# A change to a kernel

A Trainium2 kernel in Tile. Each change is traced through the code before it is run; then its result is given, and at the end why.

## The inputs

From the reference program:

~~~python
D_MODEL = 1024
BATCH = 1
SEQ = 256
DEPTH = 1
CONV_WIDTH = D_MODEL
CONV_K = 3
SSM_EXPAND = 2
D_INNER = SSM_EXPAND * D_MODEL
SSM_HEAD_DIM = 64
SSM_HEADS = D_INNER // SSM_HEAD_DIM
SSM_GROUPS = 4
SSM_STATE = 128
SSM_CONV_K = 4
SSM_CHUNK = 256
D_XBC = D_INNER + 2 * SSM_GROUPS * SSM_STATE
N_EXPERTS = 32
TOP_K = 4
D_FF = D_MODEL
SWIGLU_LIMIT = 7.0
SWIGLU_ALPHA = 1.702
MOE_BLOCK = 256
EPS = 1e-6
N_MOD = 6
IN_SIZES = (CONV_WIDTH, CONV_WIDTH, CONV_WIDTH, D_INNER, D_XBC, SSM_HEADS, D_MODEL, D_MODEL)
IN_SPLITS = tuple(int(s) for s in np.cumsum(IN_SIZES)[:-1])
D_IN_PROJ = int(sum(IN_SIZES))
kernel_name = 'hybrid_shortconv_ssd_moe_adaln'
_drawn_inputs = setup_inputs
def setup_inputs(seed: int = 0) -> dict:
    key = jax.random.key(seed)
    k = jax.random.split(key, 24)
    n = lambda kk, shape, s: jax.random.normal(kk, shape, jnp.float32) * s
    dt0 = jnp.exp(jax.random.uniform(k[8], (DEPTH, SSM_HEADS), jnp.float32,
                                     np.log(1e-3), np.log(1e-1)))
    return {
        'x': n(k[0], (BATCH, SEQ, D_MODEL), 1.0),
        'c': n(k[1], (BATCH, D_MODEL), 1.0),
        'w_ada': n(k[2], (DEPTH, D_MODEL, N_MOD * D_MODEL), 0.5 * D_MODEL ** -0.5),
        'b_ada': n(k[3], (DEPTH, N_MOD * D_MODEL), 0.02),
        'g_mix': 1.0 + n(k[4], (DEPTH, D_MODEL), 0.05),
        'w_in': n(k[5], (DEPTH, D_MODEL, D_IN_PROJ), D_MODEL ** -0.5),
        'w_sconv': n(k[6], (DEPTH, CONV_K, CONV_WIDTH), CONV_K ** -0.5),
        'w_sconv_out': n(k[7], (DEPTH, CONV_WIDTH, D_MODEL), CONV_WIDTH ** -0.5),
        'w_ssm_conv': n(k[9], (DEPTH, SSM_CONV_K, D_XBC), SSM_CONV_K ** -0.5),
        'b_ssm_conv': n(k[10], (DEPTH, D_XBC), 0.02),
        'dt_bias': dt0 + jnp.log(-jnp.expm1(-dt0)),
        'a_log': jnp.log(jax.random.uniform(k[11], (DEPTH, SSM_HEADS), jnp.float32, 1.0, 16.0)),
        'd_skip': 1.0 + n(k[12], (DEPTH, SSM_HEADS), 0.05),
        'g_ssm_norm': 1.0 + n(k[13], (DEPTH, D_INNER), 0.05),
        'w_ssm_out': n(k[14], (DEPTH, D_INNER, D_MODEL), D_INNER ** -0.5),
        'w_o': n(k[15], (DEPTH, D_MODEL, D_MODEL), D_MODEL ** -0.5),
        'g_ffn': 1.0 + n(k[16], (DEPTH, D_MODEL), 0.05),
        'w_router': n(k[17], (DEPTH, D_MODEL, N_EXPERTS), D_MODEL ** -0.5),
        'b_router': n(k[18], (DEPTH, N_EXPERTS), 0.01),
        'w_gu': n(k[19], (DEPTH, N_EXPERTS, D_MODEL, 2 * D_FF), D_MODEL ** -0.5),
        'b_gu': n(k[20], (DEPTH, N_EXPERTS, 2 * D_FF), 0.02),
        'w_down': n(k[21], (DEPTH, N_EXPERTS, D_FF, D_MODEL), D_FF ** -0.5),
        'b_down': n(k[22], (DEPTH, N_EXPERTS, D_MODEL), 0.02),
        'g_final': 1.0 + n(k[23], (D_MODEL,), 0.05),
    }
def setup_inputs(seed=0):
    import zlib
    import numpy as np
    out = dict(_drawn_inputs(seed))
    spreads = {}
    factors = {'b_ssm_conv': 8.0,
     'd_skip': 7.838,
     'g_ssm_norm': 4.299,
     'b_router': 14.235,
     'b_gu': 8.0,
     'b_down': 21.494}
    for name, (base, spread) in spreads.items():
        noise = np.random.default_rng([zlib.crc32(name.encode()), seed]).standard_normal(out[name].shape)
        drawn = base * np.exp(spread * noise) if base else spread * noise
        out[name] = __import__('jax').numpy.asarray(drawn.astype(out[name].dtype))
    for name, factor in factors.items():
        out[name] = (out[name] * factor).astype(out[name].dtype)
    return out
~~~

## The kernel

This version passes the check below. Parts that the changes do not touch are left out, as marked.

~~~python
from contextlib import ExitStack
import concourse.bass as bass
import concourse.tile as tile
from concourse import mybir
from concourse.masks import make_identity
from concourse._compat import with_exitstack
F32 = mybir.dt.float32
F32R = mybir.dt.float32r
I32 = mybir.dt.int32
AF = mybir.ActivationFunctionType
ALU = mybir.AluOpType
PSUM = bass.MemoryType.PSUM
P = 128
D = 1024
T = 256
NE = 32
NH = 32
EPS = 1e-6
ARENA_KB = 57.5
CAP = 64
XCAP = 32
LIMIT = 7.0
IF_ENGINES = (mybir.EngineType.PE, mybir.EngineType.Activation, mybir.EngineType.DVE)
MANUAL = IF_ENGINES + (mybir.EngineType.Pool,)
def rows_bcast(ap_1d, n):
    return bass.AP(tensor=ap_1d.tensor, offset=ap_1d.offset, ap=[[0, P], [1, n]])
@with_exitstack
def hybrid_block(ctx: ExitStack, tc: tile.TileContext, x, c, w_ada, b_ada, g_mix, w_main, w_dt,
# ... lines 29 to 33 left out
    const = ctx.enter_context(tc.tile_pool(name="const", bufs=1))
    arena_pool = ctx.enter_context(tc.tile_pool(name="arena_pool", bufs=1))
    dram = ctx.enter_context(tc.tile_pool(name="dram", bufs=1, space=bass.MemoryType.DRAM))
    arena = arena_pool.tile([P, int(ARENA_KB * 256)], F32, name="arena")
    slot_pool = ctx.enter_context(tc.tile_pool(name="slot_pool", bufs=1, reuse_waits="tile"))
    def slot(i, nm, dt=F32):
        return slot_pool.tile([P, 4096], dt, tag=f"s{i}", name=nm)
    def at(kb, shape, base=None):
        n = 1
        for d in shape[1:]:
            n *= d
        o = int(kb * 256)
        v = (arena if base is None else base)[:shape[0], o:o + n]
        if len(shape) == 3:
            v = v.rearrange("p (a b) -> p a b", b=shape[2])
        elif len(shape) == 4:
            v = v.rearrange("p (a b c) -> p a b c", b=shape[2], c=shape[3])
        elif len(shape) == 6:
            v = v.rearrange("p (a b c d e) -> p a b c d e", b=shape[2], c=shape[3], d=shape[4],
                            e=shape[5])
        return v
    ring_pos = [0]
    def wload(src):
        t = at(8 * (ring_pos[0] % 3), [P, 2, D])
        ring_pos[0] += 1
        nc.sync.dma_start(t, src)
        return t
    eslots = (8, 9, 4, 5, 6, 3, 7, 0, 1, None)
    ering = {}
    eloaded = {}
    epos = [0]
    def eissue(n):
        while epos[0] < n:
            j = epos[0]
            e, i = j // 6 % NE, j % 6
            r = j % len(eslots)
            if r not in ering:
                ering[r] = at(0, [P, 4096]) if eslots[r] is None else slot(eslots[r], f"ring{r}")
            if i < 4:
                src = w_gu[0, e].rearrange("(p k) n -> p k n", k=8)[:, 2 * i:2 * i + 2]
            else:
                src = w_down[0, e].rearrange("(h p q) n -> h p q n", h=2, q=4)[i - 4]
            t = ering[r].rearrange("p (a b) -> p a b", b=2048 if i < 4 else D)
            nc.sync.dma_start(t, src)
            eloaded[j] = t
            epos[0] += 1
    ident = const.tile([P, P], F32, name="ident")
# ... lines 81 to 84 left out
    misc = slot_pool.tile([P, 640], F32R, tag="misc", name="misc")
# ... lines 86 to 93 left out
    slot_id = const.tile([P, T], F32, name="slot_id")
# ... lines 95 to 97 left out
    nwt = const.tile([P, 4, 2], F32, name="nwt")
    def rsqrt_mean(dst, src, n):
        w = dst.shape[-1]
        h, a, b = (nwt[:, i, 0:w] for i in range(3))
        bits = b.bitcast(I32)
        nc.vector.tensor_scalar(b, src, 1.0 / n, EPS, op0=ALU.mult, op1=ALU.add)
        nc.vector.tensor_scalar(h, b, -0.5, None, op0=ALU.mult)
        nc.vector.tensor_scalar(bits, bits, 1, None, op0=ALU.logical_shift_right)
        nc.vector.tensor_scalar(dst.bitcast(I32), bits, -1.0, float(0x5F3759DF), op0=ALU.mult,
                                op1=ALU.add)
        for _ in range(3):
            nc.vector.tensor_tensor(a, dst, dst, op=ALU.mult)
            nc.vector.tensor_tensor(a, a, h, op=ALU.mult)
            nc.vector.scalar_tensor_tensor(dst, a, 1.5, dst, op0=ALU.add, op1=ALU.mult)
    mixer = ExitStack()
    ps = mixer.enter_context(tc.tile_pool(name="ps", bufs=2, space=PSUM, reuse_waits="tile"))
    def pmm(nm, shape=(P, 2, T)):
        return ps.tile(list(shape), F32, tag="mm", name=nm, bufs=3)
    def paux(nm, shape):
        return ps.tile(list(shape), F32, tag="aux", name=nm)
    def ptr(nm, shape):
        return ps.tile(list(shape), F32, tag="tr", name=nm, bufs=3)
    def split(src, hi, lo, lo_engine):
        nc.scalar.activation(hi, src, AF.Copy)
        lo_engine.tensor_tensor(lo, src, hi, op=ALU.subtract)
    def mm3(dst, w, x, first, last):
        nc.tensor.matmul(dst, w[0], x[0], start=first, stop=False)
        nc.tensor.matmul(dst, w[0], x[1], start=False, stop=False)
        nc.tensor.matmul(dst, w[1], x[0], start=False, stop=last)
    parts = [slot(i, f"parts{i}", F32R) for i in range(2)]
    halves = []
    units = []
    used = [0]
    raws = {}
    def add_weight(load, engines):
        for a, engine in enumerate(engines):
            halves.append((len(raws), load, a, engine, None))
        raws[len(raws)] = None
    def presplit(n):
        while len(units) < min(n, len(halves)):
            j = len(units)
            i, load, a, engine, unit = halves[j]
            if raws[i] is None:
                raws[i] = load()
            src = raws[i][:, a]
            if engine is None:
                units.append(src)
                continue
            t, o = unit() if unit else (parts[j % 4 // 2], 8 * (j % 2))
            hi, lo = at(o, [P, D], t), at(o + 4, [P, D], t)
            split(src, hi, lo, engine)
            units.append((hi, lo))
    def take():
        j = used[0]
        used[0] += 1
        presplit(j + 4)
        return units[j]
    v1 = at(35, [120, P])
    v2 = at(35.5, [96, P])
    C0, BA0, GM0, SW0, CB0, GN0, GF0 = 0, 8, 40, 48, 72, 96, 112
    nc.sync.dma_start(v1[C0:C0 + 8], c.rearrange("o (r p) -> (o r) p", p=P))
    nc.sync.dma_start(v1[BA0:BA0 + 32], b_ada[:, 2048:6144].rearrange("o (r p) -> (o r) p", p=P))
    nc.sync.dma_start(v1[GM0:GM0 + 8], g_mix.rearrange("o (r p) -> (o r) p", p=P))
# ... lines 161 to 168 left out
    for tb in range(2):
# ... lines 170 to 175 left out
    dtb = const.tile([NH, 1], F32, name="dtb")
    nc.scalar.dma_start(dtb, dt_bias.rearrange("o h -> h o"))
    alog = const.tile([NH, 1], F32, name="alog")
# ... lines 179 to 181 left out
    def load_ada(i):
        return wload(w_ada[0, P * i:P * i + P, 0:2048].rearrange("p (a n) -> p a n", a=2))
# ... lines 184 to 191 left out
    TMP = 51.03125
# ... lines 193 to 199 left out
    xss = const.tile([P, 2], F32, name="xss")
    rs = const.tile([P, 2], F32, name="rs")
    for tb in range(2):
        nc.scalar.activation(xn[:, tb], x_t[:, tb], AF.Square, accum_out=xss[:, tb:tb + 1])
    rsqrt_mean(rs, xss, D)
    for tb in range(2):
        nc.vector.tensor_scalar(xn[:, tb], x_t[:, tb], rs[:, tb:tb + 1], None, op0=ALU.mult)
    def ada_mm(pm, i, w):
        for r in range(4):
            nc.tensor.matmul(pm[32 * r:32 * r + 32], cond[:, i:i + 1].to_broadcast([P, 32]),
                             w[:, r // 2, 512 * (r % 2):512 * (r % 2) + 512],
                             start=(i == 0), stop=(i == 7))
# ... lines 212 to 230 left out
    rcol = const.tile([P, 4, 8], F32, name="rcol")
    slot_bc = slot(4, "slot_bc")
    rrow = at(14, [8, P], slot_bc)
    mod_d = dram.tile([4, D], F32, name="mod_d")
    row_loaded = {}
    def load_row(n):
        if n < 32 and n not in row_loaded:
            r, k = n // 8, n % 8
            row_loaded[n] = at(4 + 4 * (n % 3), [P, D], row_ebuf)
            nc.sync.dma_start(row_loaded[n],
                              w_ada[0, P * k:P * k + P, 2048 + D * r:3072 + D * r])
    def row_step(n):
        r, k = n // 8, n % 8
        col = cond[:, k:k + 1]
        if k == 0:
            nc.vector.tensor_scalar(row_acc, row_loaded[n], col, None, op0=ALU.mult)
        else:
            nc.vector.scalar_tensor_tensor(row_acc, row_loaded[n], col, row_acc,
                                           op0=ALU.mult, op1=ALU.add)
        load_row(n + 3)
        if k < 7:
            return
        def total():
            pr = paux(f"pr{r}", [P, 8])
            for j in range(8):
                nc.tensor.matmul(pr[:, j:j + 1], row_acc[:, P * j:P * j + P], ones[:, 0:1],
                                 start=True, stop=True)
            rc = rcol[:, r]
            nc.vector.tensor_tensor(rc, pr, v1t[:, BA0 + 8 * r:BA0 + 8 * r + 8], op=ALU.add)
            if r == 2:
                nc.vector.scalar_tensor_tensor(rc, rc, 1.0, v1t[:, GF0:GF0 + 8], op0=ALU.add,
                                               op1=ALU.mult)
            later.append(turn)
        def turn():
            pt = ptr(f"prt{r}", [8, P])
            nc.tensor.transpose(pt, rcol[:, r], ident)
            nc.vector.tensor_copy(rrow, pt)
            nc.gpsimd.dma_start(mod_d[r].rearrange("(j p) -> j p", p=P), rrow)
        later.append(total)
    def mod_rows(r):
        src = mod_d[r]
        return bass.AP(tensor=src.tensor, offset=src.offset, ap=[[0, P], [1, D]])
    row_next = [0]
    def rows_here(n):
        rows_at[len(items) - 1] = list(range(row_next[0], row_next[0] + n))
        row_next[0] += n
    def add(load, engines, run):
        add_weight(load, engines)
        items.append(run)
    def main(j):
        return lambda: wload(w_main[j].rearrange("p a k n -> p a (k n)"))
    POOL2 = (nc.gpsimd, nc.gpsimd)
    MIXED = (nc.gpsimd, nc.vector)
    slot_xs = slot(6, "slot_xs")
    slot_h = slot(3, "slot_h", F32R)
    hT_hi = at(0, [P, 8, T], slot_h)
    hT_lo = at(8, [P, 8, T], slot_h)
    hT_f = at(0, [P, 8, T], slot_xs)
    def make_h():
        for kp in range(4):
            xp = pmm(f"xp{kp}") if kp < 3 else paux(f"xp{kp}", [P, 2, T])
            for a in range(2):
                for tb in range(2):
                    k = 2 * kp + a
                    nc.tensor.transpose(xp[:, a, tb * P:tb * P + P], xn[:, tb, k * P:k * P + P],
                                        ident)
            for a in range(2):
                k = 2 * kp + a
                nc.scalar.activation(hT_hi[:, k], xp[:, a], AF.Identity,
                                     bias=mflat[:, k:k + 1], scale=gsc[:, k:k + 1])
                nc.vector.tensor_scalar(hT_f[:, k], xp[:, a], gsc[:, k:k + 1], mflat[:, k:k + 1],
                                        op0=ALU.mult, op1=ALU.add)
                eng = nc.gpsimd if a == 0 else nc.vector
                eng.tensor_tensor(hT_lo[:, k], hT_f[:, k], hT_hi[:, k], op=ALU.subtract)
    def proj(dst, w, x, first=True, last=True):
        for k in range(8):
            sl = slice(P * k, P * k + P)
            mm3(dst, (w[0][:, sl], w[1][:, sl]), (x[0][:, k], x[1][:, k]),
                first and k == 0, last and k == 7)
    hx = (hT_hi, hT_lo)
    def proj_pair(pm, x=hx, between=None):
        for a in range(2):
            proj(pm[:, a], take(), x)
            if a == 0 and between:
                between()
    acum = at(34, [NH, T])
    dtx, dz, du, dl, dc, dtv = (at(28 + i, [NH, T]) for i in range(6))
    def run_dt():
# ... lines 319 to 325 left out
        na = const.tile([NH, 1], F32, name="na")
# ... lines 327 to 341 left out
    def turn_dt():
        dac_p = ptr("dac_p", [P, 4, NH])
        for tb in range(2):
            nc.tensor.transpose(dac_p[:, tb], acum[:, tb * P:tb * P + P], ident[:NH, :NH])
            nc.tensor.transpose(dac_p[:, 2 + tb], dtv[:, tb * P:tb * P + P], ident[:NH, :NH])
        nc.vector.tensor_copy(dac, dac_p)
    def load_dt():
        t = at(8 * (ring_pos[0] % 3), [P, 2, D])
        ring_pos[0] += 1
        nc.sync.dma_start(t[:, 0], w_dt.rearrange("p k n -> p (k n)"))
        return t
# ... lines 353 to 370 left out
        def finish():
            for a in range(2):
                nc.scalar.activation(dsts[a], ts[a], AF.Silu,
                                     bias=v1t[:, CB0 + ch + a:CB0 + ch + a + 1])
# ... lines 375 to 381 left out
        def run_xs(i=i):
            conv_pair(i, [xs[:, i], xs[:, i + 1]])
            if i == 0:
                turn_dt()
# ... lines 386 to 390 left out
    def cb_group(g):
        pcb = paux(f"pcb{g}", [P, 384])
        nc.tensor.matmul(pcb[:, 0:256], bcx[:, g, 0:P], bcx[:, 4 + g], start=True, stop=True)
        nc.tensor.matmul(pcb[:, 256:384], bcx[:, g, P:T], bcx[:, 4 + g, P:T], start=True, stop=True)
        nc.vector.tensor_tensor(cbm[:, g, 0:P], pcb[:, 0:P], upper, op=ALU.mult)
        nc.vector.tensor_copy(cbm[:, g, P:256], pcb[:, P:256])
        nc.vector.tensor_tensor(cbm[:, g, 256:384], pcb[:, 256:384], upper, op=ALU.mult)
    def xs_tok(i):
        pt = ptr(f"xst{i}", [P, 2, 2, P])
        for a in range(2):
            for tb in range(2):
                nc.tensor.transpose(pt[:, tb, a], xs[:, i + a, tb * P:tb * P + P], ident)
        nc.vector.tensor_tensor(
            xst[:, :, P * i:P * i + 256].rearrange("p t (h c) -> p t h c", c=64),
            pt.rearrange("p t a (h c) -> p t (a h) c", c=64),
            dac[:, 2:4, 2 * i:2 * i + 4].unsqueeze(3).to_broadcast([P, 2, 4, 64]), op=ALU.mult)
    for j in range(8):
        i = 2 * j
        def run_z(i=i):
            pm = pmm(f"pz{i}")
            proj_pair(pm)
            nc.scalar.activation(yz[:, i:i + 2], pm, AF.Silu)
            xs_tok(i)
            if i % 4 == 2:
                cb_group(i // 4)
# ... lines 416 to 435 left out
    sq = at(0, [P, 4, T], slot_bc)
    gn_r = const.tile([P, 4, 2], F32, name="gn_r")
# ... lines 438 to 440 left out
        py = ptr(f"py{hp}", [P, T])
# ... lines 442 to 456 left out
        for tb in range(2):
# ... lines 458 to 462 left out
        def finish():
            pb = ptr(f"pb{g}", [P, T])
            for tb in range(2):
                nc.tensor.matmul(pb[:, tb * P:tb * P + P], rg[:, tb:tb + 1].to_broadcast([P, P]),
                                 ident, start=True, stop=True)
            for i in range(4):
                ch = 4 * g + i
                nc.vector.scalar_tensor_tensor(yz[:, ch], yz[:, ch],
                                               v1t[:, GN0 + ch:GN0 + ch + 1], pb,
                                               op0=ALU.mult, op1=ALU.mult)
        return finish
    ssd_at = {}
    ssd_late = []
    def place_ssd(pos, fn):
        ssd_at.setdefault(pos, []).append(fn)
    for hp in range(16):
        pos = hp * 20 // 15
        place_ssd(pos, lambda hp=hp: ssd_scores(hp))
# ... lines 481 to 484 left out
    def ssd_step():
        late, ssd_late[:] = ssd_late[:], []
        for fn in ssd_at.get(ssd_pos[0], []) + late:
            fn()
        ssd_pos[0] += 1
# ... lines 490 to 493 left out
    def run_sb(cp):
        pm = pmm(f"psb{cp}")
        proj_pair(pm, between=ssd_step)
        nc.scalar.activation(sb, pm, AF.Copy)
        ssd_step()
# ... lines 499 to 513 left out
    def run_sc(cp):
        pm = pmm(f"psc{cp}")
        proj_pair(pm, between=ssd_step)
        nc.vector.tensor_tensor(vs[:, 2 * cp:2 * cp + 2], ct, pm, op=ALU.mult)
        ssd_step()
    for cp in range(4):
        for i, (j, run) in enumerate(((0, run_sb), (8, run_sx), (4, run_sc))):
            add(main(j + cp), POOL2, lambda run=run, cp=cp: run(cp))
            if 1 <= 3 * cp + i <= 8:
                rows_here(1)
    merge_t = {}
    sg0 = at(TMP, [P, 2, 2, T])
    m_f = at(TMP, [P, 2, T])
    yar = at(40, [P, 6, T])
    ybr = at(24, [P, 6, T])
    sgt = [at(30, [P, 2, T]), at(46, [P, 2, T])]
    gate1 = at(TMP + 2, [P, D])
    bcs1 = at(24, [P, D])
    bcs2 = at(40, [P, D])
    o_acc = at(32, [P, 2, D])
    gt2 = at(44, [P, D])
    bgu = at(28, [P, 512])
    wr = at(49, [P, 8, NE])
    br = at(50.34375, [P, NE])
    def split_y(i, lo_engine):
        for h in range(2):
            sl = slice(8 * i + 4 * h, 8 * i + 4 * h + 4)
            split(yz[:, sl], merge_t["y"][0][:, sl], merge_t["y"][1][:, sl], lo_engine)
    def split_x():
        slot_v, slot_yh, slot_yl, slot_m = (slot(i, f"slot_m{i}", F32R) for i in (4, 5, 6, 7))
        merge_t["v"] = (at(0, [P, 8, T], slot_v), at(8, [P, 8, T], slot_v))
        merge_t["y"] = (at(0, [P, 16, T], slot_yh), at(0, [P, 16, T], slot_yl))
        merge_t["m"] = (at(0, [P, 6, T], slot_m), at(6, [P, 6, T], slot_m))
        split(vs, *merge_t["v"], nc.vector)
        split_y(0, nc.vector)
    def merged(cp, m):
        m_hi, m_lo = merge_t["m"]
        sl = slice(2 * cp, 2 * cp + 2)
        nc.scalar.activation(m_hi[:, sl], m, AF.Copy)
        nc.vector.tensor_tensor(m_lo[:, sl], m, m_hi[:, sl], op=ALU.subtract)
    def run_gate0(s):
        pm = pmm(f"pg0{s}")
        def between():
            if s == 0:
                for fn in ssd_late:
                    fn()
        proj_pair(pm, between=between)
        if s == 0:
            split_x()
        nc.scalar.activation(sg0[:, s], pm, AF.Sigmoid)
        if s == 1:
            split_y(1, nc.gpsimd)
    def run_ya(cp):
        pm = pmm(f"pya{cp}")
        proj_pair(pm, merge_t["v"])
        if cp == 0:
            nc.vector.tensor_tensor(sg0[:, 0], sg0[:, 0], pm, op=ALU.mult)
        else:
            nc.scalar.activation(yar[:, 2 * cp - 2:2 * cp], pm, AF.Copy)
    def run_yb(j):
        pm = pmm(f"pyb{j}", (P, T))
        for a in range(2):
            proj(pm, take(), [y[:, 8 * a:8 * a + 8] for y in merge_t["y"]], a == 0, a == 1)
        if j < 2:
            nc.vector.tensor_tensor(sg0[:, 1, j], sg0[:, 1, j], pm, op=ALU.mult)
        else:
            nc.scalar.activation(ybr[:, j - 2], pm, AF.Copy)
        if j == 1:
            nc.vector.tensor_tensor(sgt[0], sg0[:, 0], sg0[:, 1], op=ALU.add)
            merged(0, sgt[0])
    def run_gate(cp, s):
        pm = pmm(f"pg{cp}{s}")
        proj_pair(pm)
        t, r = sgt[s], (yar, ybr)[s][:, 2 * cp - 2:2 * cp]
        nc.scalar.activation(t, pm, AF.Sigmoid)
        nc.vector.tensor_tensor(t, t, r, op=ALU.mult)
        if s == 0:
            return
        m = m_f if cp == 3 else sgt[0]
        nc.vector.tensor_tensor(m, sgt[0], sgt[1], op=ALU.add)
        if cp < 3:
            merged(cp, m)
    def gate_load(cp, s):
        return lambda: wload(w_gate[cp, s].rearrange("p a k n -> p a (k n)"))
    extra = {}
    def after(fn):
        extra.setdefault(len(items) - 1, []).append(fn)
    for s in range(2):
        add(gate_load(0, s), MIXED, lambda s=s: run_gate0(s))
    for cp in range(4):
        add(lambda cp=cp: wload(w_sconv_out[cp].rearrange("p a k n -> p a (k n)")), MIXED,
            lambda cp=cp: run_ya(cp))
        if cp == 0:
            after(lambda: eissue(2))
    for j in range(8):
        add(lambda j=j: wload(w_ssm_out[j].rearrange("p (a k) n -> p a (k n)", a=2)), MIXED,
            lambda j=j: run_yb(j))
        if j == 2:
            after(lambda: nc.sync.dma_start(gate1, mod_rows(0)))
        if j == 4:
            after(lambda: eissue(3))
    for cp in range(1, 4):
        for s in range(2):
            add(gate_load(cp, s), MIXED, lambda cp=cp, s=s: run_gate(cp, s))
            if cp == 1 and s == 0:
                after(lambda: nc.sync.dma_start(o_acc, x[0].rearrange("(t p) d -> p t d", p=P)))
            if cp == 1 and s == 1:
                after(lambda: eissue(4))
            if cp == 2 and s == 1:
                after(lambda: eissue(5))
            if cp == 3 and s == 0:
                after(lambda: nc.sync.dma_start(bcs2, mod_rows(2)))
                after(lambda: nc.sync.dma_start(wr, w_router[0].rearrange("(k p) e -> p k e", p=P)))
                after(lambda: nc.sync.dma_start(br, rows_bcast(b_router, NE)))
    wo_slot = []
    def wo_unit(i):
        if not wo_slot:
            wo_slot.append(slot(3, "parts_o", F32R))
        return wo_slot[0], 8 * i
    def wo_load(u):
        if u == 0:
            ring_pos[0] = -(-ring_pos[0] // 3) * 3
        return wload(w_o[0, 256 * u:256 * u + 256].rearrange("(k p) n -> p k n", p=P))
    n_half = len(halves)
    for u in range(4):
        for a in range(2):
            halves.append((len(raws), lambda u=u: wo_load(u), a, MIXED[a] if u < 3 else None,
                           (lambda a=a: wo_unit(a)) if u == 2 else None))
        raws[len(raws)] = None
    presplit(3)
    make_h()
    for i, run in enumerate(items):
# ... lines 646 to 649 left out
        run()
        for fn in late:
            fn()
        for n in rows_at.get(i, []):
            row_step(n)
        for fn in extra.get(i, []):
            fn()
    presplit(len(halves))
    wos = units[n_half:]
    nc.sync.dma_start(bcs1, mod_rows(1))
    nc.sync.dma_start(gt2, mod_rows(3))
    for q in range(4):
        nc.sync.dma_start(bgu[32 * q:32 * q + 32], b_gu[0, :, 512 * q:512 * q + 512])
    h2 = at(16, [P, 2, 8, P])
    x2T = at(8, [P, 8, P])
    ss2 = const.tile([P, 2, 2], F32, name="ss2")
    rs2 = const.tile([P, 2], F32, name="rs2")
    lgc = const.tile([P, NE], F32, name="lgc")
    lg = const.tile([P, 2, NE], F32, name="lg")
    mask = const.tile([P, 2, NE], F32, name="mask")
    wt = const.tile([P, 2, NE], F32, name="wt")
    posm = const.tile([P, 2, NE], F32, name="posm")
    m8 = const.tile([P, 2, 8], F32, name="m8")
    nmx = const.tile([P, 2], F32, name="nmx")
    sm = const.tile([P, 2], F32, name="sm")
    cnt = const.tile([P, NE], I32, name="cnt")
    cmax = const.tile([P, 1], F32, name="cmax")
    cnt_max = const.tile([P, 1], I32, name="cnt_max")
    place = dict(xg=24, sel=30, selx=31, g=40, u=42, pw=48, pwT=49.5, aT=51.5, ysb=53.5)
    def mt(tag, shape):
        return at(place[tag], shape)
    def one_hot(dst, e, tb, base, weights):
        n = dst.shape[-1]
        if weights:
            nc.vector.tensor_scalar(dst, slot_id[:, base:base + n], posm[:, tb, e:e + 1],
                                    wt[:, tb, e:e + 1], op0=ALU.is_equal, op1=ALU.mult)
        else:
            nc.vector.tensor_scalar(dst, slot_id[:, base:base + n], posm[:, tb, e:e + 1], None,
                                    op0=ALU.is_equal)
    def select_block(a, b, tb):
        sel = mt("sel", [P, 2, 2 * CAP])
        for i, e in enumerate((a, b)):
            one_hot(sel[:, tb, CAP * i:CAP * i + CAP], e, tb, 0, False)
    def prepare_router():
        t = sgt[0].rearrange("p a b -> p (a b)")[:, 0:8 * NE]
        tk = t.rearrange("p (k e) -> p k e", e=NE)
        nc.vector.tensor_tensor(tk, wr, rcol[:, 1].unsqueeze(2).to_broadcast([P, 8, NE]),
                                op=ALU.mult)
        n = 4 * NE
        while n >= NE:
            nc.vector.tensor_tensor(t[:, 0:n], t[:, 0:n], t[:, n:2 * n], op=ALU.add)
            n //= 2
        pc = paux("pc", [P, NE])
        nc.tensor.matmul(pc, ones, t[:, 0:NE], start=True, stop=True)
        nc.vector.tensor_tensor(lgc, pc, br, op=ALU.add)
        nc.vector.tensor_tensor(wr, wr, rcol[:, 2].unsqueeze(2).to_broadcast([P, 8, NE]),
                                op=ALU.mult)
    def nat(v):
        return v.rearrange("t (p k) -> t p k", k=8)
    def h2_half(tb, hh):
        return h2[:, tb, :, 64 * hh:64 * hh + 64].rearrange("t k p -> t p k")
    def w_out(tb, hooks):
        m_hi, m_lo = merge_t["m"]
        tk = slice(tb * P, tb * P + P)
        for hh in range(2):
            sl = slice(512 * hh, 512 * hh + 512)
            po = pmm(f"po{tb}{hh}", (P, 512))
            for k in range(8):
                if k < 6:
                    mm3(po, (m_hi[:, k, tk], m_lo[:, k, tk]), (wos[k][0][:, sl], wos[k][1][:, sl]),
                        k == 0, False)
                else:
                    nc.tensor.matmul(po, m_f[:, k - 6, tk], wos[k][:, sl], start=False,
                                     stop=(k == 7))
                for fn in hooks.get((hh, k), []):
                    fn()
            nc.vector.tensor_tensor(po, po, gate1[:, sl], op=ALU.mult)
            nc.vector.tensor_tensor(o_acc[:, tb, sl], o_acc[:, tb, sl], po, op=ALU.add)
            nc.scalar.activation(po, o_acc[:, tb, sl], AF.Square, accum_out=ss2[:, tb, hh:hh + 1])
            nc.gpsimd.tensor_tensor(h2_half(tb, hh), nat(o_acc[:, tb, sl]), nat(bcs2[:, sl]),
                                    op=ALU.mult)
    pls = {}
    def turn_x2(tb, hh):
        pt = ptr(f"x2T{tb}{hh}", [P, 4, P])
        for k in range(4):
            nc.tensor.transpose(pt[:, k], o_acc[:, tb, 512 * hh + P * k:512 * hh + P * k + P], ident)
        nc.scalar.activation(x2T[:, 4 * hh:4 * hh + 2], pt[:, 0:2], AF.Copy)
        nc.vector.tensor_copy(x2T[:, 4 * hh + 2:4 * hh + 4], pt[:, 2:4])
    def logits(tb, hh):
        if hh == 0:
            pls[tb] = paux(f"pl{tb}", [P, NE])
        for k in range(4 * hh, 4 * hh + 4):
            nc.tensor.matmul(pls[tb], x2T[:, k], wr[:, k], start=(k == 0), stop=(k == 7))
    def rms(tb):
        nc.vector.tensor_tensor(ss2[:, tb, 0:1], ss2[:, tb, 0:1], ss2[:, tb, 1:2], op=ALU.add)
        rsqrt_mean(rs2[:, tb:tb + 1], ss2[:, tb, 0:1], D)
    def choose(tb):
        l, m, w = lg[:, tb], mask[:, tb], wt[:, tb]
        nc.vector.scalar_tensor_tensor(l, pls[tb], rs2[:, tb:tb + 1], lgc, op0=ALU.mult,
                                       op1=ALU.add)
        nc.vector.max(m8[:, tb], l)
        nc.vector.tensor_scalar(nmx[:, tb:tb + 1], m8[:, tb, 0:1], -1.0, None, op0=ALU.mult)
        nc.vector.memset(m8[:, tb, 4:8], 3.0e38)
        nc.vector.match_replace(m, m8[:, tb], l, -3.0e38)
        nc.vector.tensor_tensor(m, m, l, op=ALU.not_equal)
        nc.scalar.activation(w, l, AF.Exp, bias=nmx[:, tb:tb + 1])
    def normed(tb):
        for hh in range(2):
            hv = h2_half(tb, hh)
            nc.vector.scalar_tensor_tensor(hv, hv, rs2[:, tb:tb + 1],
                                           nat(bcs1[:, 512 * hh:512 * hh + 512]),
                                           op0=ALU.mult, op1=ALU.add)
    def weights(tb):
        w, s = wt[:, tb], sm[:, tb:tb + 1]
        nc.vector.scalar_tensor_tensor(w, w, 1.0, mask[:, tb], op0=ALU.mult, op1=ALU.mult,
                                       accum_out=s)
        nc.vector.reciprocal(s, s)
        nc.vector.tensor_scalar(w, w, s, None, op0=ALU.mult)
    pps = {}
    def count(tb):
        if tb == 0:
            pps[0] = ptr("pp0", [P, NE])
            pps[1] = paux("pp1", [P, 2, NE])
            nc.tensor.matmul(pps[0], strict, mask[:, 0], start=True, stop=True)
            nc.tensor.matmul(pps[1][:, 0], ones, mask[:, 0], start=True, stop=False)
            nc.tensor.matmul(pps[1][:, 1], ones, mask[:, 0], start=False, stop=False)
        else:
            nc.tensor.matmul(pps[1][:, 0], strict, mask[:, 1], start=False, stop=False)
            nc.tensor.matmul(pps[1][:, 1], ones, mask[:, 1], start=False, stop=True)
        pp = pps[0] if tb == 0 else pps[1][:, 0]
        nc.vector.scalar_tensor_tensor(posm[:, tb], pp, 1.0, mask[:, tb], op0=ALU.add,
                                       op1=ALU.mult)
        select_block(0, 1, tb)
    pgs = {}
    def gather_first(tb):
        sel = mt("sel", [P, 2, 2 * CAP])
        for q in range(2):
            if tb == 0:
                pgs[q] = pmm(f"pgat{q}", (P, 4, P))
            for k in range(4):
                nc.tensor.matmul(pgs[q][:, k], h2[:, tb, 4 * q + k], sel[:, tb],
                                 start=(tb == 0 and k == 0), stop=(tb == 1 and k == 3))
            if tb == 1:
                nc.scalar.activation(mt("xg", [P, 8, P])[:, 4 * q:4 * q + 4], pgs[q], AF.Copy)
    w_out(0, {(0, 3): [prepare_router]})
    w_out(1, {(0, 1): [lambda: turn_x2(0, 0)],
              (0, 2): [lambda: turn_x2(0, 1)],
              (0, 3): [lambda: logits(0, 0), lambda: rms(0)],
              (0, 4): [lambda: logits(0, 1), lambda: choose(0), lambda: weights(0),
                       lambda: normed(0)],
              (1, 1): [lambda: count(0), lambda: turn_x2(1, 0)],
              (1, 3): [lambda: logits(1, 0)],
              (1, 4): [lambda: gather_first(0)]})
    eissue(6)
    bd = mt("ysb", [NE, D])
    nc.sync.dma_start(bd, b_down[0])
    eissue(9)
    turn_x2(1, 1)
    logits(1, 1)
    eissue(10)
    rms(1)
    choose(1)
    count(1)
    normed(1)
    gather_first(1)
    weights(1)
    nc.vector.tensor_copy(cnt, pps[1][:, 1])
    nc.vector.tensor_reduce(cmax, pps[1][:, 1], axis=mybir.AxisListType.X, op=ALU.max)
    nc.vector.tensor_copy(cnt_max, cmax)
    mixer.close()
    ps2 = ctx.enter_context(tc.tile_pool(name="ps2", bufs=2, space=PSUM, reuse_waits="tile"))
    ux = slot_pool.tile([P, 640], F32, tag="misc", name="ux")[:64, 0:512]
    def add_b_down(tb):
        wtT_p = ps2.tile([NE, P], F32, tag="tr", name=f"wtT_p{tb}")
        nc.tensor.transpose(wtT_p, wt[:, tb], ident)
        wtT = mt("aT", [NE, P])
        nc.vector.tensor_copy(wtT, wtT_p)
        for hh in range(2):
            sl = slice(512 * hh, 512 * hh + 512)
            pb = ps2.tile([P, 512], F32, tag="gc", name=f"pbd{tb}{hh}")
            nc.tensor.matmul(pb, wtT, bd[:, sl], start=True, stop=True)
            t = mt("g", [P, 512])
            nc.vector.tensor_tensor(t, pb, gt2[:, sl], op=ALU.mult)
            nc.vector.tensor_tensor(o_acc[:, tb, sl], o_acc[:, tb, sl], t, op=ALU.add)
    def load_expert(e):
        eissue(6 * e + 6)
        tiles = [eloaded.pop(6 * e + i) for i in range(6)]
        return tiles[:4], tiles[4:]
    def gather(xg, sel, n, nm):
        step = min(8, 512 // n)
        for k0 in range(0, 8, step):
            pg = ps2.tile([P, step, n], F32, tag="gc", name=f"pgat{nm}{k0}")
            for k in range(step):
                for tb in range(2):
                    nc.tensor.matmul(pg[:, k], h2[:, tb, k0 + k], sel[:, tb], start=(tb == 0),
                                     stop=(tb == 1))
            nc.scalar.activation(xg[:, k0:k0 + step], pg, AF.Copy)
    def select(a, b):
        for tb in range(2):
            select_block(a, b, tb)
    def gather_pair(a):
        gather(mt("xg", [P, 8, 2 * CAP]), mt("sel", [P, 2, 2 * CAP]), 2 * CAP, f"{a}")
    def weigh(a, b):
        pw = mt("pw", [P, 2, 3 * CAP])
        for tb in range(2):
            for i, e in enumerate((a, b, a)):
                one_hot(pw[:, tb, CAP * i:CAP * i + CAP], e, tb, 0, True)
    def turn_weights(a):
        pw = mt("pw", [P, 2, 3 * CAP])
        pt = ps2.tile([P, 2, 2, P], F32, tag="tr", name=f"ppw{a}")
        for s in range(2):
            for tb in range(2):
                nc.tensor.transpose(pt[:, s, tb], pw[:, tb, CAP * s:CAP * s + 2 * CAP], ident)
        nc.vector.tensor_copy(mt("pwT", [P, 2, 2, P]), pt)
    def swiglu(pg, pu, g, u):
        nc.vector.tensor_scalar(g, pg, LIMIT, None, op0=ALU.min)
        nc.scalar.activation(pg, g, AF.Sigmoid, scale=1.702)
        nc.vector.tensor_scalar(u, pu, LIMIT, -LIMIT, op0=ALU.min, op1=ALU.max)
        nc.vector.scalar_tensor_tensor(u, u, 1.0, g, op0=ALU.add, op1=ALU.mult)
        nc.vector.tensor_tensor(u, u, pg, op=ALU.mult)
    def gate_up(e, w, xg, s0):
        pgu = [ps2.tile([P, 512], F32, tag=f"gu{i}", name=f"pgu{e}{i}", bufs=1) for i in range(2)]
# ... lines 872 to 883 left out
    def act(pgu):
        g = mt("g", [P, 512])
        u = mt("u", [P, 512])
        swiglu(pgu[0], pgu[1], g, u)
        return u
    def turn(e, u):
        pt = ps2.tile([P, 4, P], F32, tag="tr", name=f"pact{e}")
        for q in range(4):
            nc.tensor.transpose(pt[:, q], u[:, q:512:4], ident)
        aT = mt("aT", [P, 4, P])
        nc.scalar.activation(aT, pt, AF.Copy)
        return aT
    def down(w, aT, outs, cgs):
        for h in range(2):
            for q in range(4):
                for dh in range(2):
                    cg = cgs[dh]
                    nc.tensor.matmul(outs[dh][64 * cg:64 * cg + 64], aT[:, q, 64 * h:64 * h + 64],
                                     w[h][:, q, 512 * dh:512 * dh + 512],
                                     start=(h == 0 and q == 0), stop=(h == 1 and q == 3))
    def add_out(lhs, rhs, nm):
        for tb in range(2):
            for dh in range(2):
                pc = ps2.tile([P, 512], F32, tag="gc", name=f"pc{nm}{tb}{dh}")
                nc.tensor.matmul(pc, lhs(tb, dh), rhs(dh), start=True, stop=True)
                sl = slice(512 * dh, 512 * dh + 512)
                nc.vector.tensor_tensor(o_acc[:, tb, sl], o_acc[:, tb, sl], pc, op=ALU.add)
    def combine():
        pwT = mt("pwT", [P, 2, 2, P])
        ysb = mt("ysb", [P, 2, 512])
        add_out(lambda tb, dh: pwT[:, dh, tb], lambda dh: ysb[:, dh], "m")
    def extra_gate_up(e, w, ux):
        sel = mt("selx", [P, 2, XCAP])
        for tb in range(2):
# ... lines 918 to 920 left out
        pgx = [ps2.tile([P, 512], F32, tag="gc", name=f"pgx{e}{i}") for i in range(2)]
# ... lines 922 to 934 left out
    def extra_down(e, w, ux):
        pt = ps2.tile([P, 4, 64], F32, tag="tr", name=f"pactx{e}")
# ... lines 937 to 940 left out
        py = ps2.tile([P, 512], F32, tag="gc", name=f"pyx{e}")
# ... lines 942 to 955 left out
        for tb in range(2):
# ... lines 957 to 959 left out
        pp_ = ps2.tile([P, 2, 2, P], F32, tag="tr", name=f"ppwx{e}")
        for tb in range(2):
# ... lines 962 to 970 left out
        def over_gate_up():
            with tc.If(rv > CAP):
                extra_gate_up(e, w[0], ux)
# ... lines 974 to 984 left out
    def leftover():
        for e in range(NE):
            w = load_expert(NE + e)
            for base in (CAP + XCAP, CAP + XCAP + P):
# ... lines 989 to 996 left out
                pt = ps2.tile([n, 2, P], F32, tag="tr", name=f"ppwl{e}")
# ... lines 998 to 1001 left out
                py = [ps2.tile([n, 512], F32, tag=f"y{i}", name=f"pyl{e}{i}", bufs=1)
                      for i in range(2)]
                for h in range(2):
                    pgu = [ps2.tile([n, 512], F32, tag=f"gu{i}", name=f"pgul{e}{i}", bufs=1)
# ... lines 1006 to 1017 left out
                    pa = ps2.tile([P, 4, n], F32, tag="tr", name=f"pactl{e}")
# ... lines 1019 to 1032 left out
    for pr in range(NE // 2):
# ... lines 1034 to 1036 left out
        py = [ps2.tile([P, 512], F32, tag=f"y{i}", name=f"py{pr}{i}", bufs=1) for i in range(2)]
        def fill_a():
            if pr > 0:
                combine()
            else:
                add_b_down(0)
            weigh(a, b)
            if not last:
                select(b + 1, b + 2)
        def fill_b():
            turn_weights(a)
            if pr == 0:
                add_b_down(1)
            if not last:
                gather_pair(b + 1)
# ... lines 1052 to 1064 left out
    fs = const.tile([P, 2], F32, name="fs")
    for tb in range(2):
        sq = mt("xg", [P, D])
# ... lines 1068 to 1072 left out
_INS = ['x', 'c', 'w_ada', 'b_ada', 'g_mix', 'w_main', 'w_dt', 'w_gate', 'w_sconv', 'w_sconv_out',
        'w_ssm_conv', 'b_ssm_conv', 'dt_bias', 'a_log', 'd_skip', 'g_ssm_norm', 'w_ssm_out', 'w_o',
        'g_ffn', 'w_router', 'b_router', 'w_gu', 'b_gu', 'w_down', 'b_down', 'g_final']
_OUTS = [((1, 256, 1024), 'float32')]
def _layout(inputs):
    import numpy as _np
    a = {k: _np.asarray(v) for k, v in inputs.items()}
    w_in = a.pop('w_in')[0].reshape(8, 128, 10272)
    a['w_main'] = w_in[:, :, :8192].reshape(8, 128, 32, 2, 128).transpose(2, 1, 3, 0, 4)
    a['w_dt'] = w_in[:, :, 8192:8320].transpose(1, 0, 2)
    a['w_gate'] = w_in[:, :, 8224:].reshape(8, 128, 2, 4, 2, 128).transpose(3, 2, 1, 4, 0, 5)
    a['w_sconv_out'] = a['w_sconv_out'][0].reshape(8, 128, 4, 2, 128).transpose(2, 1, 3, 0, 4)
    a['w_ssm_out'] = a['w_ssm_out'][0].reshape(16, 128, 8, 128).transpose(2, 1, 0, 3)
    a['g_final'] = a['g_final'].reshape(1, -1)
    return {k: _np.ascontiguousarray(a[k]) for k in _INS}
def kernel(**inputs):
# ... lines 1089 to 1095 left out
    for name, a in _layout(inputs).items():
        arrays[f"in_{name}_dram"] = a
        args.append(nc.dram_tensor(f"in_{name}_dram", a.shape, _mybir.dt.from_np(a.dtype), kind="ExternalInput").ap())
    for i, (shape, dtype) in enumerate(_OUTS):
        dt = _mybir.dt.from_np(_np.dtype(dtype))
        args.append(nc.dram_tensor(f"out_{i}_dram", shape, dt, kind="ExternalOutput").ap())
# ... lines 1102 to 1107 left out
~~~

## The check

Each version is built for the chip and then run in the instruction-level simulator with its race detector on. The run must end, and the outputs must be finite and agree with the reference within bounds. A version can fail by a data race, a semaphore race, a deadlock, NaN or inf, wrong values, a read of memory that it has not written, or a refusal by the build. The simulator fills memory that was never written with NaN and refuses most reads of bytes that still belong to an earlier tile. Tile gives a tile its slot at its first write; tiles of one tag take their slots in the order in which the code first writes them, while other ready work may be reordered; a deadlock over slots is found when the kernel is built.

## Change 1, to the kernel above

~~~diff
--- before.py
+++ after.py
@@ -56,7 +56,8 @@
     def wload(src):
         t = at(8 * (ring_pos[0] % 3), [P, 2, D])
         ring_pos[0] += 1
-        nc.sync.dma_start(t, src)
+        nc.sync.dma_start(t if len(src.shape) == 3 else
+                          t.rearrange("p a (k n) -> p a k n", n=src.shape[-1]), src)
         return t
     eslots = (8, 9, 4, 5, 6, 3, 7, 0, 1, None)
     ering = {}
@@ -131,19 +132,16 @@
     raws = {}
     def add_weight(load, engines):
         for a, engine in enumerate(engines):
-            halves.append((len(raws), load, a, engine, None))
+            halves.append((len(raws), load, a, engine))
         raws[len(raws)] = None
     def presplit(n):
         while len(units) < min(n, len(halves)):
             j = len(units)
-            i, load, a, engine, unit = halves[j]
+            i, load, a, engine = halves[j]
             if raws[i] is None:
                 raws[i] = load()
             src = raws[i][:, a]
-            if engine is None:
-                units.append(src)
-                continue
-            t, o = unit() if unit else (parts[j % 4 // 2], 8 * (j % 2))
+            t, o = parts[j % 4 // 2], 8 * (j % 2)
             hi, lo = at(o, [P, D], t), at(o + 4, [P, D], t)
             split(src, hi, lo, engine)
             units.append((hi, lo))
@@ -278,7 +276,7 @@
         add_weight(load, engines)
         items.append(run)
     def main(j):
-        return lambda: wload(w_main[j].rearrange("p a k n -> p a (k n)"))
+        return lambda: wload(w_main[j])
     POOL2 = (nc.gpsimd, nc.gpsimd)
     MIXED = (nc.gpsimd, nc.vector)
     slot_xs = slot(6, "slot_xs")
@@ -523,7 +521,6 @@
                 rows_here(1)
     merge_t = {}
     sg0 = at(TMP, [P, 2, 2, T])
-    m_f = at(TMP, [P, 2, T])
     yar = at(40, [P, 6, T])
     ybr = at(24, [P, 6, T])
     sgt = [at(30, [P, 2, T]), at(46, [P, 2, T])]
@@ -543,7 +540,7 @@
         slot_v, slot_yh, slot_yl, slot_m = (slot(i, f"slot_m{i}", F32R) for i in (4, 5, 6, 7))
         merge_t["v"] = (at(0, [P, 8, T], slot_v), at(8, [P, 8, T], slot_v))
         merge_t["y"] = (at(0, [P, 16, T], slot_yh), at(0, [P, 16, T], slot_yl))
-        merge_t["m"] = (at(0, [P, 6, T], slot_m), at(6, [P, 6, T], slot_m))
+        merge_t["m"] = (at(0, [P, 8, T], slot_m), at(8, [P, 8, T], slot_m))
         split(vs, *merge_t["v"], nc.vector)
         split_y(0, nc.vector)
     def merged(cp, m):
@@ -589,24 +586,22 @@
         nc.vector.tensor_tensor(t, t, r, op=ALU.mult)
         if s == 0:
             return
-        m = m_f if cp == 3 else sgt[0]
-        nc.vector.tensor_tensor(m, sgt[0], sgt[1], op=ALU.add)
-        if cp < 3:
-            merged(cp, m)
+        nc.vector.tensor_tensor(t, sgt[0], t, op=ALU.add)
+        merged(cp, t)
     def gate_load(cp, s):
-        return lambda: wload(w_gate[cp, s].rearrange("p a k n -> p a (k n)"))
+        return lambda: wload(w_gate[cp, s])
     extra = {}
     def after(fn):
         extra.setdefault(len(items) - 1, []).append(fn)
     for s in range(2):
         add(gate_load(0, s), MIXED, lambda s=s: run_gate0(s))
     for cp in range(4):
-        add(lambda cp=cp: wload(w_sconv_out[cp].rearrange("p a k n -> p a (k n)")), MIXED,
+        add(lambda cp=cp: wload(w_sconv_out[cp]), MIXED,
             lambda cp=cp: run_ya(cp))
         if cp == 0:
             after(lambda: eissue(2))
     for j in range(8):
-        add(lambda j=j: wload(w_ssm_out[j].rearrange("p (a k) n -> p a (k n)", a=2)), MIXED,
+        add(lambda j=j: wload(w_ssm_out[j].rearrange("p (a k) n -> p a k n", a=2)), MIXED,
             lambda j=j: run_yb(j))
         if j == 2:
             after(lambda: nc.sync.dma_start(gate1, mod_rows(0)))
@@ -617,29 +612,17 @@
             add(gate_load(cp, s), MIXED, lambda cp=cp, s=s: run_gate(cp, s))
             if cp == 1 and s == 0:
                 after(lambda: nc.sync.dma_start(o_acc, x[0].rearrange("(t p) d -> p t d", p=P)))
-            if cp == 1 and s == 1:
-                after(lambda: eissue(4))
-            if cp == 2 and s == 1:
-                after(lambda: eissue(5))
             if cp == 3 and s == 0:
                 after(lambda: nc.sync.dma_start(bcs2, mod_rows(2)))
                 after(lambda: nc.sync.dma_start(wr, w_router[0].rearrange("(k p) e -> p k e", p=P)))
                 after(lambda: nc.sync.dma_start(br, rows_bcast(b_router, NE)))
-    wo_slot = []
-    def wo_unit(i):
-        if not wo_slot:
-            wo_slot.append(slot(3, "parts_o", F32R))
-        return wo_slot[0], 8 * i
     def wo_load(u):
-        if u == 0:
-            ring_pos[0] = -(-ring_pos[0] // 3) * 3
-        return wload(w_o[0, 256 * u:256 * u + 256].rearrange("(k p) n -> p k n", p=P))
+        hh, kh = u // 2, u % 2
+        return wload(w_o[0, 512 * kh:512 * kh + 512, 512 * hh:512 * hh + 512]
+                     .rearrange("(a k p) n -> p a k n", a=2, p=P))
     n_half = len(halves)
     for u in range(4):
-        for a in range(2):
-            halves.append((len(raws), lambda u=u: wo_load(u), a, MIXED[a] if u < 3 else None,
-                           (lambda a=a: wo_unit(a)) if u == 2 else None))
-        raws[len(raws)] = None
+        add_weight(lambda u=u: wo_load(u), MIXED)
     presplit(3)
     make_h()
     for i, run in enumerate(items):
@@ -654,14 +637,13 @@
             row_step(n)
         for fn in extra.get(i, []):
             fn()
-    presplit(len(halves))
-    wos = units[n_half:]
+    presplit(n_half + 4)
     nc.sync.dma_start(bcs1, mod_rows(1))
     nc.sync.dma_start(gt2, mod_rows(3))
     for q in range(4):
         nc.sync.dma_start(bgu[32 * q:32 * q + 32], b_gu[0, :, 512 * q:512 * q + 512])
     h2 = at(16, [P, 2, 8, P])
-    x2T = at(8, [P, 8, P])
+    x2T = at(8, [P, 2, 8, P])
     ss2 = const.tile([P, 2, 2], F32, name="ss2")
     rs2 = const.tile([P, 2], F32, name="rs2")
     lgc = const.tile([P, NE], F32, name="lgc")
@@ -708,38 +690,37 @@
         return v.rearrange("t (p k) -> t p k", k=8)
     def h2_half(tb, hh):
         return h2[:, tb, :, 64 * hh:64 * hh + 64].rearrange("t k p -> t p k")
-    def w_out(tb, hooks):
+    def w_out(tb, hh, hooks):
         m_hi, m_lo = merge_t["m"]
         tk = slice(tb * P, tb * P + P)
-        for hh in range(2):
-            sl = slice(512 * hh, 512 * hh + 512)
-            po = pmm(f"po{tb}{hh}", (P, 512))
-            for k in range(8):
-                if k < 6:
-                    mm3(po, (m_hi[:, k, tk], m_lo[:, k, tk]), (wos[k][0][:, sl], wos[k][1][:, sl]),
-                        k == 0, False)
-                else:
-                    nc.tensor.matmul(po, m_f[:, k - 6, tk], wos[k][:, sl], start=False,
-                                     stop=(k == 7))
-                for fn in hooks.get((hh, k), []):
-                    fn()
-            nc.vector.tensor_tensor(po, po, gate1[:, sl], op=ALU.mult)
-            nc.vector.tensor_tensor(o_acc[:, tb, sl], o_acc[:, tb, sl], po, op=ALU.add)
-            nc.scalar.activation(po, o_acc[:, tb, sl], AF.Square, accum_out=ss2[:, tb, hh:hh + 1])
-            nc.gpsimd.tensor_tensor(h2_half(tb, hh), nat(o_acc[:, tb, sl]), nat(bcs2[:, sl]),
-                                    op=ALU.mult)
+        sl = slice(512 * hh, 512 * hh + 512)
+        po = pmm(f"po{tb}{hh}", (P, 512))
+        for k in range(8):
+            w = [h[:, 512 * (k % 2):512 * (k % 2) + 512] for h in units[n_half + 4 * hh + k // 2]]
+            mm3(po, (m_hi[:, k, tk], m_lo[:, k, tk]), w, k == 0, k == 7)
+            for fn in hooks.get(k, []):
+                fn()
+        nc.vector.tensor_tensor(po, po, gate1[:, sl], op=ALU.mult)
+        nc.vector.tensor_tensor(o_acc[:, tb, sl], o_acc[:, tb, sl], po, op=ALU.add)
+    def squares(tb, hh):
+        sl = slice(512 * hh, 512 * hh + 512)
+        t = paux(f"sq{tb}{hh}", [P, 512])
+        nc.scalar.activation(t, o_acc[:, tb, sl], AF.Square, accum_out=ss2[:, tb, hh:hh + 1])
+        nc.gpsimd.tensor_tensor(h2_half(tb, hh), nat(o_acc[:, tb, sl]), nat(bcs2[:, sl]),
+                                op=ALU.mult)
     pls = {}
     def turn_x2(tb, hh):
+        squares(tb, hh)
         pt = ptr(f"x2T{tb}{hh}", [P, 4, P])
         for k in range(4):
             nc.tensor.transpose(pt[:, k], o_acc[:, tb, 512 * hh + P * k:512 * hh + P * k + P], ident)
-        nc.scalar.activation(x2T[:, 4 * hh:4 * hh + 2], pt[:, 0:2], AF.Copy)
-        nc.vector.tensor_copy(x2T[:, 4 * hh + 2:4 * hh + 4], pt[:, 2:4])
+        nc.scalar.activation(x2T[:, tb, 4 * hh:4 * hh + 2], pt[:, 0:2], AF.Copy)
+        nc.vector.tensor_copy(x2T[:, tb, 4 * hh + 2:4 * hh + 4], pt[:, 2:4])
     def logits(tb, hh):
         if hh == 0:
             pls[tb] = paux(f"pl{tb}", [P, NE])
         for k in range(4 * hh, 4 * hh + 4):
-            nc.tensor.matmul(pls[tb], x2T[:, k], wr[:, k], start=(k == 0), stop=(k == 7))
+            nc.tensor.matmul(pls[tb], x2T[:, tb, k], wr[:, k], start=(k == 0), stop=(k == 7))
     def rms(tb):
         nc.vector.tensor_tensor(ss2[:, tb, 0:1], ss2[:, tb, 0:1], ss2[:, tb, 1:2], op=ALU.add)
         rsqrt_mean(rs2[:, tb:tb + 1], ss2[:, tb, 0:1], D)
@@ -769,7 +750,7 @@
     def count(tb):
         if tb == 0:
             pps[0] = ptr("pp0", [P, NE])
-            pps[1] = paux("pp1", [P, 2, NE])
+            pps[1] = pmm("pp1", (P, 2, NE))
             nc.tensor.matmul(pps[0], strict, mask[:, 0], start=True, stop=True)
             nc.tensor.matmul(pps[1][:, 0], ones, mask[:, 0], start=True, stop=False)
             nc.tensor.matmul(pps[1][:, 1], ones, mask[:, 0], start=False, stop=False)
@@ -785,22 +766,21 @@
         sel = mt("sel", [P, 2, 2 * CAP])
         for q in range(2):
             if tb == 0:
-                pgs[q] = pmm(f"pgat{q}", (P, 4, P))
+                pgs[q] = (pmm, ptr)[q](f"pgat{q}", (P, 4, P))
             for k in range(4):
                 nc.tensor.matmul(pgs[q][:, k], h2[:, tb, 4 * q + k], sel[:, tb],
                                  start=(tb == 0 and k == 0), stop=(tb == 1 and k == 3))
             if tb == 1:
                 nc.scalar.activation(mt("xg", [P, 8, P])[:, 4 * q:4 * q + 4], pgs[q], AF.Copy)
-    w_out(0, {(0, 3): [prepare_router]})
-    w_out(1, {(0, 1): [lambda: turn_x2(0, 0)],
-              (0, 2): [lambda: turn_x2(0, 1)],
-              (0, 3): [lambda: logits(0, 0), lambda: rms(0)],
-              (0, 4): [lambda: logits(0, 1), lambda: choose(0), lambda: weights(0),
-                       lambda: normed(0)],
-              (1, 1): [lambda: count(0), lambda: turn_x2(1, 0)],
-              (1, 3): [lambda: logits(1, 0)],
-              (1, 4): [lambda: gather_first(0)]})
+    w_out(0, 0, {})
+    w_out(1, 0, {2 * i + 1: [lambda i=i: presplit(n_half + 5 + i)] for i in range(4)})
+    prepare_router()
     eissue(6)
+    w_out(0, 1, {1: [lambda: turn_x2(0, 0)], 3: [lambda: logits(0, 0)],
+                 4: [lambda: turn_x2(1, 0)], 6: [lambda: logits(1, 0)]})
+    w_out(1, 1, {1: [lambda: turn_x2(0, 1)], 2: [lambda: rms(0)],
+                 3: [lambda: logits(0, 1), lambda: choose(0), lambda: normed(0)],
+                 6: [lambda: count(0)], 7: [lambda: gather_first(0)]})
     bd = mt("ysb", [NE, D])
     nc.sync.dma_start(bd, b_down[0])
     eissue(9)
@@ -812,6 +792,7 @@
     count(1)
     normed(1)
     gather_first(1)
+    weights(0)
     weights(1)
     nc.vector.tensor_copy(cnt, pps[1][:, 1])
     nc.vector.tensor_reduce(cmax, pps[1][:, 1], axis=mybir.AxisListType.X, op=ALU.max)
~~~

### Trace

1. The hunks in order.
- `wload`: a 4-D source gets a 4-D view of the arena ring slot (0, 8, 16 KB).
- `add_weight`, `presplit`: every half is split into `parts[j % 4 // 2]`.
- `main`, `gate_load`, `w_sconv_out`, `w_ssm_out`: 4-D sources.
- `m_f` is removed; `merge_t["m"]` becomes two [P, 8, T] views of tag s7.
- `run_gate`: the sum goes to `sgt[1]`, with `merged` for cp 1 to 3.
- The early `eissue(4)`, `eissue(5)`, `parts_o` and the `ring_pos` rounding are removed.
- `wo_load`: quarter blocks of `w_o`; `presplit(n_half + 4)`.
- `x2T`: [P, 2, 8, P], arena 8 to 16 KB.
- `w_out(tb, hh)`; the new `squares` takes an `aux` tile.
- `pps[1]` moves from `aux` to `mm`; `pgs[1]` from `mm` to `tr`.
- A new call order; `eissue(6)` and `weights(0)` move.

2. Shapes and indices. `w_main[j]` is (128, 2, 8, 128), so n = 128 and the view is [P, 2, 8, 128]. For `wo_load`, 512 rows give a = 2, k = 2, and n = 512 gives [P, 2, 2, 512]. Unit `n_half + 2u + a` with u = 2hh + kh holds rows 512kh + 256a + 128k + p. `w_out` reads unit `4 * hh + k // 2`, columns `512 * (k % 2)`. For k = 0 these are rows 0 to 127. For k = 5, unit 2 (kh = 1, a = 0), second half, gives rows 640 to 767. For k = 7, rows 896 to 1023. Each equals 128k. `m_hi` and `m_lo` take 2048 floats each of the 4096, and `merged(3, t)` writes chunks 6 and 7 before `w_out`.

3. Is a `parts` unit overwritten before its last read? Unit n_half + 4 + i has the place of unit n_half + i. In `w_out(1, 0)` the hook at k = 2i + 1 calls `presplit(n_half + 5 + i)`, which creates unit n_half + 4 + i. Unit n_half + i is read at k = 2i and 2i + 1, and `mm3` for that k precedes the hook. The last `take()` has j = n_half − 1 and presplits to unit n_half + 2; unit n_half + 3 follows the last gate projection. No live unit is lost.

4. Does `x2T` or `h2` (8 to 24 KB) overwrite a raw weight? Loads u = 2 and u = 3 are traced at hooks k = 1 and k = 5 of `w_out(1, 0)`, and the last split at k = 7. The first `turn_x2` comes later, in `w_out(0, 1)`, so any ring position is free by then. `eissue(6)` reaches j = 5, whose slot is `eslots[5] = 3`; tag s3 holds only `slot_h`, last read by the final gate projection. `eissue(9)` takes s7, s0, s1 after the last `w_out`.

5. Tag `mm` has `bufs=3`. First writes are po00, po10, po01, po11, pp1, pgat0. The last three are live together, which fits once po01 is released by the add that ends `w_out(0, 1)`.

6. Tag `tr` has `bufs=3`. First writes are x2T00, x2T10, x2T01, pp0, pgat1, x2T11. `pp0` is freed by the `posm` write in `count(0)`. `pgat1` lives until `gather_first(1)`, leaving two slots for x2T11, enough for it.

7. Tag `aux` has the pool's `bufs=2`. The traced order of first writes:
- `pc` in `prepare_router`, read once for `lgc`;
- `sq00` in `turn_x2(0, 0)`, hook 1 of `w_out(0, 1)`;
- `pl0` in `logits(0, 0)`, hook 3, `start=True` at k = 0;
- `sq10` in `turn_x2(1, 0)`, hook 4;
- `pl1` in `logits(1, 0)`, hook 6;
- `sq01` in `turn_x2(0, 1)`, hook 1 of `w_out(1, 1)`;
- `sq11` in `turn_x2(1, 1)`.

Each `sq` tile has one accessor, its activation, and is released after it. `pl0` is last read in `choose(0)`, and `pl1` in `choose(1)`.

8. Which slot does `sq01` get? `sq00` takes one slot and `pl0` the other. `sq10` takes the slot that `sq00` left, and `pl1` takes it after `sq10`. Both slots are then held. By the stated order of first writes within a tag, `sq01` comes after `pl1`, so it needs `pl0` or `pl1` released.
- `pl0` is released after `scalar_tensor_tensor(l, pls[tb], rs2[:, tb:tb + 1], lgc, ...)` with tb = 0. That needs `rs2[:, 0:1]` from `rms(0)`. Its first line reads `ss2[:, tb, 1:2]`, which is the `accum_out=ss2[:, tb, hh:hh + 1]` of `squares(0, 1)`, the very activation that first writes `sq01`.
- `pl1` is released after `choose(1)`, which needs `rms(1)` and thus `ss2[:, 1, 1:2]`. That comes from the activation writing `sq11`, which is ordered behind `sq01`.

Neither holder can finish without `sq01` being written. The cycle consists of data dependencies and slot order only, so reordering other ready work cannot break it.

9. Remaining places. `squares` writes fp32 from ScalarE into one 2 KiB bank. The Trainium skill, page "PSUM — Partial Sum Buffer", allows ScalarE writes of 4-byte dtypes and denies GpSimd any PSUM access; the GpSimd multiply uses `h2`, `o_acc` and `bcs2`, all arena views. PSUM stays at 3 + 2 + 3 = 8 banks, since no new tile exceeds 2 KiB. `weights(0)` precedes the first weighted `one_hot` and `add_b_down`, while `select_block` passes `False` and does not read `wt`. `prepare_router` uses `sgt[0]` (30 to 31 KB) after the last gate add; `sel` at 30 KB is written later in `count(0)`. `bgu` at 28 to 30 KB follows the last `ybr` read. `pps[1]` keeps one `start=True` on disjoint columns of its own bank. The bodies of `expert` and `gate_up` are left out and are not judged.

10. Weighing. Steps 2 to 6 and 9 show no fault. Step 8 shows a slot cycle on `aux` that holds on every schedule: `pl0` and `pl1` occupy both slots while `sq01`, which both depend on, needs one. A deadlock over slots is found when the kernel is built, ahead of anything the simulator could report. The version is expected to fail as a deadlock.

Verdict before the run: it deadlocks (chance of passing: 3 in 100).

### Result

The version deadlocked.

~~~text
DeadlockException: Deadlock detected!
Tile ring7_4187 (needed by I-4188, InstDMACopy from kernel.py::78) is waiting for a slot of tag 's0' of pool 'slot_pool' (bufs=1); all of that tag's slots are held by parts0_85.
Tile ring8_4189 (needed by I-4190, InstDMACopy from kernel.py::78) is waiting for a slot of tag 's1' of pool 'slot_pool' (bufs=1); all of that tag's slots are held by parts1_86.
Tile ring6_4185 (needed by I-4186, InstDMACopy from kernel.py::78) is waiting for a slot of tag 's7' of pool 'slot_pool' (bufs=1); all of that tag's slots are held by slot_m7_2860.
Tile sq01_4109 (needed by I-4110, InstActivation from kernel.py::708) is waiting for a slot of tag 'aux' of pool 'ps' (bufs=2); all of that tag's slots are held by pl0_4068, pl1_4092.
If the tiles on a line above must be live at the same time, raise bufs= for their tag or give some of them another tag.
  line 1083, in kernel: with _tile.TileContext(nc) as tc:
~~~

## Trying a fix

Step 8 found this fault. The message's `aux` line is its cycle: `sq01_4109`, needed by I-4110, waits while `pl0_4068` and `pl1_4092` hold both slots. The lines for `s7`, `s0` and `s1` name holders that `w_out` reads. Squares need a tag with a free slot.

~~~diff
--- before.py
+++ after.py
@@ -705,5 +705,5 @@
     def squares(tb, hh):
         sl = slice(512 * hh, 512 * hh + 512)
-        t = paux(f"sq{tb}{hh}", [P, 512])
+        t = ptr(f"sq{tb}{hh}", [P, 512])
         nc.scalar.activation(t, o_acc[:, tb, sl], AF.Square, accum_out=ss2[:, tb, hh:hh + 1])
         nc.gpsimd.tensor_tensor(h2_half(tb, hh), nat(o_acc[:, tb, sl]), nat(bcs2[:, sl]),
~~~

`aux` then carries only `pc`, `pl0` and `pl1`, of which two are live together. On `tr`, `sq01` can take one of three slots without any logits finishing. The tightest point is `sq11` and `x2T11` beside `pgat1`: exactly three. `pp0` is released by `count(0)`. PSUM stays at eight banks. The remaining risk is a race or a wrong value that the build failure hid. Chance of passing: 80 in 100.

The patched version passed the check.

The run confirms that the patched version builds and passes on values and races in the simulator; it was not run on a chip. The patch cures the cycle: `sq01` no longer depends on the logits finishing to get a slot. The sentence that `aux` then carries only `pc`, `pl0` and `pl1` holds from `prepare_router` on; earlier stages also put `xp3`, the `pr` tiles and the `pcb` tiles there. No part of the change is given up, but squares and transposes now share three `tr` slots. Calling `logits(1, 0)` after `choose(0)` is another place to mend, untested.

## Why change 1 failed

The rule comes from the check's description and the message: a tile takes its slot at its first write, in code order within its tag, and waits while every slot is held. A tile whose write must precede the last use of every holder therefore waits for ever. Before the change the Square activation wrote into `po`, a tile already placed on tag `mm`, so it asked for no slot of `aux`.

On a chip. The build stops while the instructions are being ordered, so no program exists and nothing reaches a chip.

The trace in hindsight. Step 8 decided it, using step 7's list of first writes on `aux`. Step 4's "tag s3 holds only `slot_h`" rested on printed lines alone, since left-out lines may also take slots, and the step checked only j = 5 of `eissue(6)`, not j = 3 and 4. The patched version leaves the code of steps 2 to 4 unchanged and passes, which settles these doubts for the simulator run. No second fault showed.

To carry over. When a change adds a tile to a tag or reorders stages so that tiles stay live longer, list the tag's first writes in code order against `bufs`. Then check whether every holder's last use depends on the instruction waiting for a slot, including through its `accum_out` or through a tile queued behind it in the tag. If one holder's last use does not, and neither it nor any work it waits for is held up behind that instruction (as by the written order of an engine under `manual_schedule`), its release lets the waiting tile in.
